# A change to a kernel

A Trainium2 kernel in raw Bass. Each change is traced through the code before it is run; then its result is given, and at the end why.

## The inputs

From the reference program:

~~~python
D_MODEL = 1024
BATCH = 1
SEQ = 256
DEPTH = 2
N_MIXERS = 2
N_GLA_LAYERS = (DEPTH + 1) // 2
N_SB_LAYERS = DEPTH // 2
D_FF = 2816
EPS = 1e-6
GLA_HEADS = 4
GLA_DK = D_MODEL // 2
GLA_DV = D_MODEL
GLA_HK = GLA_DK // GLA_HEADS
GLA_HV = GLA_DV // GLA_HEADS
GLA_GATE_RANK = 16
GLA_GATE_TAU = 16.0
GLA_CHUNK = 64
GLA_IN_COLS = GLA_DK + GLA_DK + GLA_DV + GLA_DV + GLA_GATE_RANK
SB_HEADS = 16
SB_HD = D_MODEL // SB_HEADS
SB_QBLOCK = 128
SB_IN_COLS = 3 * D_MODEL
DEPTH_2 = 1
D_MIX = D_MODEL
D_CONV = D_MIX // 2
D_ATTN = D_MIX - D_CONV
CONV_WIDTH = 3
CONV_GROUPS = 8
HEAD_DIM = 64
V_DIM = 2 * HEAD_DIM
N_HEADS = D_ATTN // V_DIM
Q_WIDTH = N_HEADS * 2 * HEAD_DIM
D_IN = 3 * D_CONV + 2 * Q_WIDTH + N_HEADS * V_DIM
Q_BLOCK = 128
N_EXPERT_GROUPS = 4
EXPERTS_PER_GROUP = 8
TOP_K = 2
D_EXPERT = D_MODEL // 2
_drawn_inputs = setup_inputs
def setup_inputs(seed=0):
    out = dict(first_inputs(seed))
    for name, value in second_inputs(seed + 1).items():
        if name != "x":
            out[name + "_2"] = value
    return out
def setup_inputs(seed=0):
    import zlib
    import numpy as np
    out = dict(_drawn_inputs(seed))
    spreads = {}
    factors = {'conv_out_g_2': 12.511,
     'q_norm_g_2': 4.094,
     'k_norm_g_2': 4.936,
     'lambda_k2_2': 3.907,
     'attn_subln_g_2': 13.408,
     'lambda_q1_2': 2.948,
     'ffn_norm_g_2': 5.352}
    for name, (base, spread) in spreads.items():
        noise = np.random.default_rng([zlib.crc32(name.encode()), seed]).standard_normal(out[name].shape)
        drawn = base * np.exp(spread * noise) if base else spread * noise
        out[name] = __import__('jax').numpy.asarray(drawn.astype(out[name].dtype))
    for name, factor in factors.items():
        out[name] = (out[name] * factor).astype(out[name].dtype)
    return out
~~~

## The kernel

This version passes the check below. Parts that the changes do not touch are left out, as marked.

~~~python
from contextlib import ExitStack
import numpy as np
import concourse.bass as bass
from concourse import mybir
F32 = mybir.dt.float32
F32R = mybir.dt.float32r
I32 = mybir.dt.int32
U32 = mybir.dt.uint32
ALU = mybir.AluOpType
ACT = mybir.ActivationFunctionType
AX = mybir.AxisListType.X
P = 128
TOKENS = 256
TT = TOKENS // P
D = 1024
KD = D // P
EPS = 1e-6
BANK = 512
SLOT = 2048
RING = 3
# ... lines 21 to 24 left out
IN_CHUNKS = 6
# ... lines 26 to 28 left out
GLA_HEADS, GLA_K, GLA_V, GLA_RANK = 4, 128, 256, 16
GLA_TAU = 16.0
GLA_COLS = IN_CHUNKS * BANK + GLA_RANK
# ... lines 32 to 62 left out
def build(nc, t, out):
    ctx = ExitStack()
    with ctx:
# ... lines 66 to 72 left out
        high = sb("high", [P, RING, SLOT], F32R)
# ... lines 74 to 78 left out
        hT_high, hT_low = (hT[:, i, :].rearrange("p (k n) -> p k n", k=KD) for i in range(2))
# ... lines 80 to 85 left out
        proj = sb("proj", [P, TT, GLA_COLS])
# ... lines 87 to 97 left out
        ident = sb("ident", [P, P])
# ... lines 99 to 105 left out
        gla_gain = sb("gla_gain", [P, GLA_V])
# ... lines 107 to 119 left out
        psum = ctx.enter_context(nc.psum_tensor("psum", [P, 8, BANK], F32))
        def banks(a, n=1):
            return psum[:, a:a + n, :].rearrange("p b n -> p (b n)")
# ... lines 123 to 132 left out
        rounded, split, used = sem("rounded"), sem("split"), sem("used")
# ... lines 134 to 140 left out
        x_half, x6_ready, squares, rstd_ready, h_ready = (sem(n) for n in ("x_half", "x6_ready", "squares", "rstd_ready",
# ... lines 142 to 144 left out
        turned, turn_high, turn_low = sem("turned"), sem("turn_high"), sem("turn_low")
# ... lines 146 to 149 left out
        block_summed, block_normed, block_silu, block_act, block_high = (
            sem("block_" + n) for n in ("summed", "normed", "silu", "act", "high"))
        in_first, in_copied = sem("in_first"), [sem("in_copied0"), sem("in_copied1")]
# ... lines 153 to 173 left out
        H_AT = {"gla": 0, "mix": 4, "n8": 7}
# ... lines 175 to 186 left out
        def round_piece(act, p, r=0):
# ... lines 188 to 190 left out
            act.activation(high[:, p % RING, :], raw_of(p), ACT.Copy).then_inc(rounded, 1)
# ... lines 192 to 195 left out
        def product(pe, psum_out, lhs_high, lhs_low, rhs_high, rhs_low, start, stop=False):
            pe.matmul(psum_out, lhs_high, rhs_high, start=start, stop=False, skip_group_check=True)
            pe.matmul(psum_out, lhs_high, rhs_low, start=False, stop=False, skip_group_check=True)
            return pe.matmul(psum_out, lhs_low, rhs_high, start=False, stop=stop, skip_group_check=True)
# ... lines 200 to 217 left out
        def four_k(buf, p):
            return buf[:, p % RING, :].rearrange("p (k n) -> p k n", k=4)
# ... lines 220 to 234 left out
        def in_loads(sp, name):
            for n in range(IN_CHUNKS):
# ... lines 237 to 256 left out
        def wait_x(eng, k, tt, j):
            if k == 0:
                eng.wait_ge(x_loaded[tt], 16)
            elif k == 7:
# ... lines 261 to 273 left out
        def root_act(act, k, tt=1):
# ... lines 275 to 277 left out
        def rstd_dve(dve, k, tt=1):
# ... lines 279 to 281 left out
        def have_rstd(eng, k, tt=1):
# ... lines 283 to 286 left out
        def normed_x(dve, k, tt):
# ... lines 288 to 291 left out
            dve.scalar_tensor_tensor(to[:, tt, :], x[:, tt, :], rstd[:, tt:tt + 1], gain[:, 0 if k == 6 else 1, :], ALU.mult,
                                     ALU.mult).then_inc(x6_ready if k == 6 else h_ready, 1)
        X_BANK = [(7, 1), (6, 3)]
        def x_turn_pe(pe, k, tt):
            for j in range(2):
                wait_x(pe, k, tt, j)
                for i in range(4):
                    kk = 4 * j + i
                    ins = pe.transpose(banks(X_BANK[tt][j])[:, i * P:(i + 1) * P], x[:, tt, kk * P:(kk + 1) * P], ident[:, :])
                ins.then_inc(turned, 1)
        def x_turn_act(act, k, tt):
            act.wait_ge(gainT_set, 1 if k == 0 else 2)
            for j in range(2):
                act.wait_ge(turned, 4 * TURN_OF_NORM[k] + 2 * tt + j + 1)
                for i in range(4):
                    kk = 4 * j + i
                    g_at = GAIN_AT[k] + kk
                    ins = act.activation(hT_high[:, kk, tt * P:(tt + 1) * P], banks(X_BANK[tt][j])[:, i * P:(i + 1) * P],
                                         ACT.Copy, scale=gainT[:, g_at:g_at + 1])
                ins.then_inc(turn_high, 1)
        def x_turn_dve(dve, k, tt):
            for j in range(2):
                dve.wait_ge(turn_high, 4 * TURN_OF_NORM[k] + 2 * tt + j + 1)
                for i in range(4):
                    kk, tok = 4 * j + i, slice(tt * P, (tt + 1) * P)
                    g_at = GAIN_AT[k] + kk
                    ins = dve.scalar_tensor_tensor(hT_low[:, kk, tok], banks(X_BANK[tt][j])[:, i * P:(i + 1) * P],
                                                   gainT[:, g_at:g_at + 1], hT_high[:, kk, tok].bitcast(F32), ALU.mult,
# ... lines 320 to 380 left out
        def gate_up_pe(pe, q, half, tt):
            for k in range(4):
                if isinstance(q, int) and q == 0 and tt == 0 and k == 2:
                    pe.wait_ge(split, 1)
                kk, tok = 4 * half + k, slice(tt * P, (tt + 1) * P)
                ins = product(pe, GU[tt], hT_high[:, kk, tok], hT_low[:, kk, tok], four_k(high, q)[:, k, :],
                              four_k(low, q)[:, k, :], start=kk == 0, stop=kk == KD - 1)
            if tt == 1:
                ins.then_inc(used, 1)
            elif half == 1:
                ins.then_inc(gu_first, 1)
        def gate_up_turned_pe(pe, q, half, c):
            def block(k, i):
                cols = slice(i * CHUNK + c * P, i * CHUNK + (c + 1) * P)
                return four_k(high, q)[:, k, cols], four_k(low, q)[:, k, cols], BLOCK[c][:, i * BANK:(i + 1) * BANK]
            for k in range(4):
                kk = 4 * half + k
                both_parts = hT[:, :, kk * TOKENS:(kk + 1) * TOKENS]
                for i in range(2):
                    w_high, _, to = block(k, i)
                    pe.matmul(to.rearrange("p (o n) -> p o n", o=2), w_high, both_parts, start=kk == 0, stop=False,
                              skip_group_check=True)
            for k in range(4):
                kk = 4 * half + k
                for i in range(2):
                    _, w_low, to = block(k, i)
                    ins = pe.matmul(to[:, 0:TOKENS], w_low, hT_high[:, kk, :], start=False, stop=kk == KD - 1,
                                    skip_group_check=True)
            return ins
        def act_turn_pe(pe, count, tiles=(0, 1), to=TURN_A):
            for tt in tiles:
                pe.wait_ge(act_ready, count + tt + 1 - 2)
                for k in range(2):
                    ins = pe.transpose(to[:, k * TOKENS + tt * P:k * TOKENS + (tt + 1) * P],
                                       act_tok[:, tt, k * P:(k + 1) * P], ident[:, :])
            ins.then_inc(a_turned, 1)
        def down_product(pe, p, tt, k, n, start):
            tok, cols = slice(tt * P, (tt + 1) * P), slice(n * BANK, (n + 1) * BANK)
            return product(pe, Y[tt][:, cols], aT_high[:, k, tok], aT_low[:, k, tok], two_k(high, p)[:, k, cols],
                           two_k(low, p)[:, k, cols], start=start)
        def down_tile(pe, p, tt, start=False):
# ... lines 422 to 434 left out
        def ffn_pe(pe, i, k, k_next):
            b, done, a_done = FIRST_PIECE[f"ffn{i}"], N_CHUNKS * i, AS * i
            def chunk(c, m, start=False):
                at = 3 * m
                pe.wait_ge(split, b + at + 3 + scales_with(c, 3))
                for n in (1, 0) if m == 0 else (0, 1):
                    if m:
                        pe.wait_ge(block_summed, scales_with(c, 2) + (BLOCKS * i + 2 * (m - 1) + n + 1))
                    elif n == 0:
# ... lines 444 to 446 left out
                if m == 0:
                    act_turn_pe(pe, 4 * i + 2, to=FIRST_TURN)
                    have_rstd(pe, k)
                    for tt in range(TT):
                        ins = pe.matmul(ROOT_ROWS[:, tt * P:(tt + 1) * P], rstd[:, tt:tt + 1].to_broadcast([P, P]),
                                        ident[:, :], start=True, stop=True, skip_group_check=True)
# ... lines 453 to 471 left out
            if i == 0:
                pe.wait_ge(rows_loaded, 16 * len(gain_rows))
                n = 3 * FIRST_ROWS
                pe.transpose(GAIN_ROWS[:, 0:n], later_gains, ident[0:n, 0:n]).then_inc(rows_turned, 1)
# ... lines 476 to 493 left out
            def last(p, tt, kk, n):
                return down_product(pe, p, tt, kk, n, False)
# ... lines 496 to 501 left out
        def gate_act(act, tt, counter, value):
            act.wait_ge(counter, value)
            act.activation(gate[:, tt, :], GU[tt][:, 0:CHUNK], ACT.Silu, scale=rstd[:, tt:tt + 1]).then_inc(gate_ready, 1)
# ... lines 505 to 514 left out
        def ffn_act(act, i, k, k_next, aside=lambda: None):
            b, done, a_done = FIRST_PIECE[f"ffn{i}"], N_CHUNKS * i, AS * i
            def inner(number):
                act.wait_ge(a_turned, number)
                act.activation(flat(aT_high), FIRST_TURN, ACT.Copy).then_inc(a_high, 1)
            def inner_of(tt, number):
                act.wait_ge(a_turned, number)
                act.activation(inner_tile(aT_high, tt), turned_inner(tt), ACT.Copy).then_inc(a_high, 1)
            def block_silu_act(n, number):
                act.wait_ge(block_normed, number + n)
                act.activation(inner_sb[:, n, 0:TOKENS], inner_sb[:, n, 0:TOKENS], ACT.Silu).then_inc(block_silu, 1)
            def block_high_act(n, number):
                act.wait_ge(block_act, number + n)
                act.activation(aT_high[:, n, :], inner_sb[:, n, 0:TOKENS], ACT.Copy).then_inc(block_high, 1)
# ... lines 529 to 645 left out
        IN_DONE = {"gla_in": 0, "sb_in": IN_CHUNKS - 1, "mix_in": 2 * IN_CHUNKS - 1}
        def columns(name, n):
            c = {"gla_in": (0, 1, 4, 2, 3, 5), "mix_in": (3, 4, 0, 2, 1, 5)}.get(name, range(IN_CHUNKS))[n]
            return slice(c * BANK, (c + 1) * BANK)
        def in_quarters(pe, name, k_norm, after):
            b, done = FIRST_PIECE[name], IN_DONE[name]
            def quarter(n, half, tt):
                q, at = b + 2 * n + half, 2 * n + tt
                pe.wait_ge(split, q + 1)
                if half == 0 and at >= 3:
                    pe.wait_ge(in_copied[(at - 3) % 2], done + (at - 3) // 2 + 1)
                for k in range(4):
                    kk, tok = 4 * half + k, slice(tt * P, (tt + 1) * P)
                    ins = product(pe, banks(at % 3), hT_high[:, kk, tok], hT_low[:, kk, tok], four_k(high, q)[:, k, :],
                                  four_k(low, q)[:, k, :], start=kk == 0, stop=kk == KD - 1)
                if tt == 1:
                    ins.then_inc(used, 1)
                elif half == 1:
                    ins.then_inc(in_first, 1)
            first_products(pe, k_norm, lambda half, tt: quarter(0, half, tt))
            for n in range(1, IN_CHUNKS):
# ... lines 667 to 669 left out
        def out_pe(pe, name, k_next, front):
            b = FIRST_PIECE[name]
            def one(p, tt, k, n):
                j = p - b
                tok, cols = slice(tt * P, (tt + 1) * P), slice(n * BANK, (n + 1) * BANK)
                return product(pe, Y[tt][:, cols], hT_high[:, 2 * j + k, tok], hT_low[:, 2 * j + k, tok],
                               two_k(high, p)[:, k, cols], two_k(low, p)[:, k, cols], start=j == 0 and k == 0,
# ... lines 677 to 718 left out
        gdiff = area.take(1024)
        geq, gek = square[:, 0:512], square[:, 512:1024]
        gqs = [area.take(512) for _ in range(2)]
        gks = [area.take(1024) for _ in range(2)]
        gscore = area.take(1024)
        gcross = area.take(512)
        grankT = area.take(TOKENS)
        grows = area.take(TOKENS)
        glogsig = area.take(1024)
        gabs, glog = gks[0], gks[1]
        STEPS = [0, P] + LEVELS
        G_Q, G_K, G_RANK = banks(3, 2), banks(5, 2), TURN_X[0:GLA_RANK, 0:TOKENS]
        G_ROWS = TURN_X[:, TOKENS:2 * TOKENS]
        G_OUT = [banks(3, 2), banks(5, 2)]
        G_H_BANK = [[7, 3], [4, 5]]
        gdiff_q = [gdiff[:, 0:512], gate[:, :, :].rearrange("p a n -> p (a n)")]
        gdiff_k = [gdiff[:, 512:1024], act_tok[:, :, :].rearrange("p a n -> p (a n)")]
        def pairs(v, B):
            return v.rearrange("p (m n) -> p m n", n=2 * B)
        def of_head(v, hd):
            return v[:, hd * TOKENS:(hd + 1) * TOKENS]
        def gate_z(hd):
# ... lines 741 to 747 stand in the diff
                pe.wait_ge(small_low, 1)
                for k in range(KD):
                    ins = product(pe, G_RANK, gkw_high[:, k, :], gkw_low[:, k, :], hT_high[:, k, :], hT_low[:, k, :],
                                  start=k == 0, stop=k == KD - 1)
                ins.then_inc(g["rank"], 1)
                have_rstd(pe, 1)
                for tt in range(TT):
                    ins = pe.matmul(G_ROWS[:, tt * P:(tt + 1) * P], rstd[:, tt:tt + 1].to_broadcast([P, P]), ident[:, :],
                                    start=True, stop=True, skip_group_check=True)
                ins.then_inc(g["rows"], 1)
            def turn_q():
                for c in in_copied:
                    pe.wait_ge(c, 1)
                for hd in range(GLA_HEADS):
                    for tt in range(TT):
                        ins = pe.transpose(of_head(G_Q, hd)[:, tt * P:(tt + 1) * P], proj[:, tt, hd * P:(hd + 1) * P], ident[:, :])
                ins.then_inc(g["qT"], 1)
            def logits():
                pe.wait_ge(g["rankT_sb"], 1)
                for hd in range(GLA_HEADS):
# ... lines 768 to 770 left out
            def k_piece(half):
                q = b + 2 + half
                pe.wait_ge(split, q + 1)
                for hd in range(GLA_HEADS):
                    for k in range(4):
                        kk, cols = 4 * half + k, slice(hd * P, (hd + 1) * P)
                        ins = product(pe, of_head(G_K, hd), four_k(high, q)[:, k, cols], four_k(low, q)[:, k, cols],
                                      hT_high[:, kk, :], hT_low[:, kk, :], start=kk == 0 and hd % 2 == 0, stop=kk == KD - 1)
                ins.then_inc(used, 1)
            def scores(n):
                B = STEPS[n]
                if n:
                    pe.wait_ge(g["scaled"], n)
                    q, k = gqs[n % 2], gks[n % 2]
# ... lines 785 to 791 left out
                for hd in range(GLA_HEADS):
# ... lines 793 to 802 left out
            def outs(tt):
                pe.wait_ge(g["kept"], len(STEPS) - 1)
                pe.wait_ge(g["cross"], 1)
                for c in in_copied:
                    pe.wait_ge(c, 4)
                for hd in range(GLA_HEADS):
                    v = slice(1024 + hd * GLA_V, 1024 + (hd + 1) * GLA_V)
                    diag = of_head(gscore, hd)[:, tt * P:(tt + 1) * P]
                    to = of_head(G_OUT[tt], hd)
                    ins = pe.matmul(to, diag, proj[:, tt, v], start=hd % 2 == 0, stop=tt == 0, skip_group_check=True)
                    if tt:
                        ins = pe.matmul(to, gcross[:, hd * P:(hd + 1) * P], proj[:, 0, v], start=False, stop=True,
                                        skip_group_check=True)
                ins.then_inc(g["out"], 1)
            def quarter(n, half, tt):
                q, at = b + 2 * n + half, 2 * (n - 1 if n else 0) + tt
                pe.wait_ge(split, q + 1)
                if half == 0 and at == 2:
                    pe.wait_ge(g["z_read"], 2)
                if half == 0 and at >= 3:
                    pe.wait_ge(in_copied[(at - 3) % 2], (at - 3) // 2 + 1)
                for k in range(4):
                    kk, tok = 4 * half + k, slice(tt * P, (tt + 1) * P)
                    ins = product(pe, banks(at % 3), hT_high[:, kk, tok], hT_low[:, kk, tok], four_k(high, q)[:, k, :],
                                  four_k(low, q)[:, k, :], start=kk == 0, stop=kk == KD - 1)
                if tt == 1:
# ... lines 829 to 858 stand in the diff
                products(0, 1)
                products(1, 0)
                for tt in range(TT):
                    turn_half(tt, 1)
                products(1, 1)
                pe.wait_ge(turn_low, 4 * GLA_TURN + 4)
            out_pe(pe, "gla_out", 2, front)
        def gla_act(act, step):
            b = FIRST_PIECE["gla_in"]
            def piece(i):
                round_piece(act, b + i)
            def copied(n, tt, func):
                m = n - 1 if n else 0
                if tt == 0:
                    act.wait_ge(in_first, m + 1)
                else:
# ... lines 875 to 883 stand in the diff
                    ins = act.activation(of_head(gabs, hd), gate_z(hd), ACT.Abs, bias=bgk[:, hd:hd + 1])
                ins.then_inc(g["z_read"], 1)
                act.wait_ge(g["z_read"], 1)
                step(act.activation(gabs, gabs, ACT.Exp, scale=-1.0))
                act.activation(glog, gabs, ACT.Ln, bias=ones[:, 0:1]).then_inc(g["ln"], 1)
            def turned_q():
                act.wait_ge(g["qT"], 1)
                act.activation(gq, G_Q, ACT.Copy, scale=float(GLA_K) ** -0.5).then_inc(g["q_sb"], 1)
            def decays(n):
                act.wait_ge(g["diff"], n + 1)
                if n:
                    act.wait_ge(g["scaled"], n)
                act.activation(geq, gdiff_q[n % 2], ACT.Exp, scale=1.0 / GLA_TAU)
                act.activation(gek, gdiff_k[n % 2], ACT.Exp, scale=-1.0 / GLA_TAU).then_inc(g["decay"], 1)
            def cross_scores():
                act.wait_ge(g["scores"], 2)
                act.activation(gcross, score_bank(1), ACT.Copy).then_inc(g["cross"], 1)
            def out_squares(tt):
                act.wait_ge(g["out"], tt + 1)
                if tt:
                    act.wait_ge(g["summed"], tt)
                act.activation(square[:, :], G_OUT[tt], ACT.Square).then_inc(g["sq"], 1)
            def out_roots(tt):
                act.wait_ge(g["summed"], tt + 1)
                act.activation(stat[:, 16 + 4 * tt:20 + 4 * tt], stat[:, 8 + 4 * tt:12 + 4 * tt], ACT.Sqrt, scale=1.0 / GLA_V,
                               bias=eps[:, :]).then_inc(g["roots"], 1)
            def high_half(tt, j):
                act.wait_ge(turned, 4 * GLA_TURN + 2 * j + tt + 1)
                act.activation(turn_bank(hT_high, tt, j), banks(G_H_BANK[j][tt]).rearrange("p (k n) -> p k n", n=P),
                               ACT.Copy).then_inc(turn_high, 1)
            have_rstd(act, 1)
# ... lines 915 to 955 stand in the diff
            out_act(act, "gla_out", 2)
        def gla_dve(dve, step):
            b = FIRST_PIECE["gla_in"]
            def piece(i):
                split_piece(dve, b + i)
            def ranks():
                dve.wait_ge(g["rows"], 1)
# ... lines 963 to 965 left out
                dve.tensor_tensor(grankT[0:GLA_RANK, :], G_RANK, grows[0:GLA_RANK, :], ALU.mult).then_inc(g["rankT_sb"], 1)
            def min_part():
                dve.wait_ge(g["z_read"], 1)
                for hd in range(GLA_HEADS):
                    ins = dve.tensor_scalar(of_head(glogsig, hd), gate_z(hd), bgk[:, hd:hd + 1], 0.0, ALU.add, ALU.min)
                ins.then_inc(g["z_read"], 1)
            def summed_logs():
# ... lines 973 to 980 stand in the diff
            def turned_k():
                dve.wait_ge(used, b + 4)
                dve.tensor_tensor(gk.rearrange("p (h n) -> p h n", n=TOKENS), G_K.rearrange("p (h n) -> p h n", n=TOKENS),
                                  grows.rearrange("p (o n) -> p o n", o=1).to_broadcast([P, GLA_HEADS, TOKENS]),
                                  ALU.mult).then_inc(g["k_sb"], 1)
            def diff(n):
                B = STEPS[n + 1]
# ... lines 988 to 990 left out
                boundary = v[:, :, B - 1:B].to_broadcast([P, TT * GLA_HEADS * P // (2 * B), B])
# ... lines 992 to 995 left out
            def scaled(n):
                B = STEPS[n + 1]
                dve.wait_ge(g["decay"], n + 1)
                if n >= 2:
                    dve.wait_ge(g["scores"], n)
                w = {"n": B}
                to = (n + 1) % 2
                dve.tensor_tensor(gqs[to].rearrange("p (m n) -> p m n", **w), pairs(gq, B)[:, :, B:2 * B],
                                  geq.rearrange("p (m n) -> p m n", **w), ALU.mult)
                dve.tensor_tensor(pairs(gks[to], B)[:, :, 0:B], pairs(gk, B)[:, :, 0:B],
                                  gek.rearrange("p (m n) -> p m n", **w), ALU.mult).then_inc(g["scaled"], 1)
            def keep(n):
                if n >= 2:
                    dve.wait_ge(g["kept"], n - 1)
                dve.wait_ge(g["scores"], n + 1)
                B = STEPS[n]
                blocks = 2 * GLA_HEADS
                if B:
                    mask = pairs(levels[:, LEVELS.index(B), :].bitcast(I32), B)[:, :, B:2 * B]
                    mask = mask.rearrange("p (o m) n -> p o m n", o=1).to_broadcast([P, blocks, P // (2 * B), B])
                    to = gscore.rearrange("p (o m n) -> p o m n", o=blocks, n=2 * B)[:, :, :, B:2 * B]
                    src = score_bank(n).rearrange("p (o m n) -> p o m n", o=blocks, n=B)
                else:
                    mask = ident[:, :].bitcast(I32).rearrange("p (o n) -> p o n", o=1).to_broadcast([P, blocks, P])
                    to, src = (v.rearrange("p (b n) -> p b n", n=P) for v in (gscore, score_bank(0)))
                dve.copy_predicated(to, mask, src).then_inc(g["kept"], 1)
            def inverse(tt):
                sums, root, inv = (stat[:, a + 4 * tt:a + 4 * tt + 4] for a in (8, 16, 24))
                dve.wait_ge(g["sq"], tt + 1)
                dve.tensor_reduce(sums, square[:, :].rearrange("p (a b) -> p a b", b=GLA_V), AX, ALU.add).then_inc(g["summed"], 1)
                dve.wait_ge(g["roots"], tt + 1)
                step(dve.reciprocal(inv, root))
            def normed(tt, hd, by):
                c = slice(hd * GLA_V, (hd + 1) * GLA_V)
                return dve.scalar_tensor_tensor(h[:, tt, c], of_head(G_OUT[tt], hd), stat[:, 24 + 4 * tt + hd:25 + 4 * tt + hd],
                                                by, ALU.mult, ALU.mult)
            def low_half(tt, j):
                dve.wait_ge(turn_high, 4 * GLA_TURN + 2 * j + tt + 1)
                dve.tensor_tensor(turn_bank(hT_low, tt, j), banks(G_H_BANK[j][tt]).rearrange("p (k n) -> p k n", n=P),
                                  turn_bank(hT_high, tt, j).bitcast(F32), ALU.subtract).then_inc(turn_low, 1)
            have_rstd(dve, 1)
            piece(2)
            piece(3)
            ranks()
# ... lines 1040 to 1048 stand in the diff
            scaled(0)
            diff(2)
            piece(6)
# ... lines 1052 to 1097 stand in the diff
                dve.tensor_tensor(v, v, proj[:, tt, 2560:3072], ALU.mult).then_inc(h_ready, 1)
            piece(14)
            for tt in range(TT):
                low_half(tt, 1)
            out_dve(dve, "gla_out", 2)
        area = Area()
        sq_T, sk_T = area.take(2048), area.take(2048)
        UNIT_COLS = UNIT * HEAD_COLS
        ssp = [area.take(UNIT_COLS) for _ in range(2)]
        sw = [area.take(UNIT_COLS) for _ in range(6)] + [proj[:, tt, 0:UNIT_COLS] for tt in range(TT)]
# ... lines 1108 to 1118 left out
        def turn_columns(pe, dst, off, tiles, signal):
            for k in range(tiles):
                for tt in range(TT):
                    ins = pe.transpose(dst[:, k * TOKENS + tt * P:k * TOKENS + (tt + 1) * P],
                                       proj[:, tt, off + k * P:off + (k + 1) * P], ident[:, :])
# ... lines 1124 to 1126 left out
        def sb_pe(pe):
            done = IN_DONE["sb_in"]
            def turn_q(n):
                for c in in_copied:
# ... lines 1131 to 1161 left out
            def outs(j):
                pe.wait_ge(s["w"], SB_UNITS if j else 2)
                for c in in_copied:
                    pe.wait_ge(c, done + (5 if j < 2 else 6))
                dst = banks(OUT_BANK[j])
                for i in range(2):
                    u = 2 * j + i
                    w = by_head(sw[u])
                    for late in range(2):
                        for a in range(UNIT):
                            v = proj[:, late, SB_V + (UNIT * u + a) * SB_HD:SB_V + (UNIT * u + a + 1) * SB_HD]
                            at = i * TOKENS
                            to = dst[a * SB_HD:(a + 1) * SB_HD, at + late * P:at + TOKENS]
                            src = w[:, a, TOKENS:HEAD_COLS] if late else w[:, a, 0:TOKENS]
                            ins = pe.matmul(to, v, src, start=i == 0 and not late, stop=bool(late), skip_group_check=True)
                ins.then_inc(turned, 1)
            def after(n, r):
                if 1 <= n <= SB_QK_CHUNKS:
                    if r == 0:
                        turn_q(n - 1)
                    elif r == 1:
# ... lines 1183 to 1187 left out
                if n == IN_CHUNKS - 1 and r == 2:
                    outs(0)
            in_quarters(pe, "sb_in", 4, after)
            for j in range(1, OUT_PIECES):
                outs(j)
# ... lines 1193 to 1199 left out
        def sb_act(act, step):
            b, done = FIRST_PIECE["sb_in"], IN_DONE["sb_in"]
            def turned_q(n):
                act.wait_ge(s["qT"], n + 1)
                act.activation(sq_T[:, turned_cols(n)], TURN_X, ACT.Copy, scale=float(SB_HD) ** -0.5).then_inc(s["q_sb"], 1)
# ... lines 1205 to 1215 left out
            for n in range(IN_CHUNKS):
                round_piece(act, b + 2 * n + 2)
                if 1 <= n <= SB_QK_CHUNKS:
                    turned_q(n - 1)
# ... lines 1220 to 1227 left out
                act.activation(proj[:, 0, n * BANK:(n + 1) * BANK], banks((2 * n) % 3), ACT.Copy,
                               scale=rstd[:, 0:1]).then_inc(in_copied[0], 1)
# ... lines 1230 to 1232 left out
            for j in range(OUT_PIECES):
                act.wait_ge(turned, 4 * SB_TURN + j + 1)
                act.activation(flat(hT_high)[:, turned_cols(j)], banks(OUT_BANK[j]), ACT.Copy).then_inc(turn_high, 1)
            round_piece(act, FIRST_PIECE["sb_out"] + 2)
            out_act(act, "sb_out", 5)
        def sb_dve(dve, step):
# ... lines 1239 to 1252 left out
            for n in range(IN_CHUNKS):
# ... lines 1254 to 1260 left out
                dve.tensor_scalar(proj[:, 1, n * BANK:(n + 1) * BANK], banks((2 * n + 1) % 3), rstd[:, 1:2], None,
                                  ALU.mult).then_inc(in_copied[1], 1)
# ... lines 1263 to 1266 left out
            for j in range(OUT_PIECES):
                dve.wait_ge(turn_high, 4 * SB_TURN + j + 1)
                dve.tensor_tensor(flat(hT_low)[:, turned_cols(j)], banks(OUT_BANK[j]),
                                  flat(hT_high)[:, turned_cols(j)].bitcast(F32), ALU.subtract).then_inc(turn_low, 1)
# ... lines 1271 to 1294 left out
        def head_stat(hd, which):
            at = 576 + 16 * hd + 4 * ("top", "bias", "sum", "inverse").index(which)
            return params[:, at:at + 4]
        def out_stat(tt, which):
            at = 640 + 12 * tt + 4 * ("sum", "root", "inverse").index(which)
            return params[:, at:at + 4]
        MIX_LOADS = 11
        def both(off, n):
            return proj[:, :, off:off + n]
# ... lines 1304 to 1308 left out
        def mix_pe(pe):
# ... lines 1310 to 1327 left out
            def turn_a(hd):
# ... lines 1329 to 1331 left out
                for j in range(3):
                    ins = pe.transpose(TURN_X[:, j * P:(j + 1) * P], ma[hd % 2][:, j * P:(j + 1) * P], ident[:, :])
                ins.then_inc(m["aT"], 1)
            def after(n, r):
# ... lines 1336 to 1338 left out
                elif at == 10:
                    turn_qk(1)
                elif at == 12:
                    dots(0)
                elif at == 13:
                    dots(1)
                elif at == 15:
                    turn_a(0)
                    dots(2)
                elif at == 16:
                    turn_a(1)
                    dots(3)
                elif at == 19:
                    turn_a(2)
                elif at == 20:
                    turn_a(3)
            def turn_half(tt, j):
                dst = banks((ATTN_BANK if j else CONV_BANK)[tt])
                for i in range(4):
                    ins = pe.transpose(dst[:, i * P:(i + 1) * P], h[:, tt, (4 * j + i) * P:(4 * j + i + 1) * P], ident[:, :])
                ins.then_inc(turned, 1)
            def outs(tt):
                pe.wait_ge(in_copied[tt], done + IN_CHUNKS)
                pe.wait_ge(m["aT_sb"], DA_HEADS)
                dst = banks(ATTN_BANK[tt])
                for hd in range(DA_HEADS):
                    a, col = maT[hd], slice(hd * DA_V, (hd + 1) * DA_V)
                    v0, v1 = (proj[:, i, VV + hd * DA_V:VV + (hd + 1) * DA_V] for i in range(TT))
                    if tt == 0:
                        ins = pe.matmul(dst[:, col], a[:, 0:P], v0, start=hd == 0, stop=True, skip_group_check=True)
                    else:
                        pe.matmul(dst[:, col], a[:, P:2 * P], v0, start=hd == 0, stop=False, skip_group_check=True)
                        ins = pe.matmul(dst[:, col], a[:, 2 * P:], v1, start=False, stop=True, skip_group_check=True)
                ins.then_inc(m["out"], 1)
            in_quarters(pe, "mix_in", 7, after)
            def front(products):
                outs(0)
                outs(1)
                pe.wait_ge(h_ready, H_AT["mix"] + 1)
                for tt in range(TT):
                    turn_half(tt, 0)
# ... lines 1380 to 1384 left out
                for tt in range(TT):
                    pe.wait_ge(h_ready, H_AT["mix"] + 2 + tt)
                    turn_half(tt, 1)
# ... lines 1388 to 1390 left out
        def mix_act(act, step):
            b, done = FIRST_PIECE["mix_in"], IN_DONE["mix_in"]
            def copies(n):
                act.wait_ge(in_first, done + n + 1)
                act.activation(proj[:, 0, columns("mix_in", n)], banks((2 * n) % 3), ACT.Copy,
                               scale=rstd[:, 0:1]).then_inc(in_copied[0], 1)
                act.wait_ge(used, b + 2 * n + 2)
                act.activation(proj[:, 1, columns("mix_in", n)], banks((2 * n + 1) % 3), ACT.Copy,
                               scale=rstd[:, 1:2]).then_inc(in_copied[1], 1)
            def qk_root(i):
                for c in in_copied:
# ... lines 1402 to 1408 left out
            def turned_qk(i):
# ... lines 1410 to 1412 left out
                act.activation((mqT, mkT)[i], banks(3 + 2 * i, 2), ACT.Copy, scale=(q_gain, k_gain)[i]).then_inc(m["qk_sb"], 1)
# ... lines 1414 to 1423 left out
            def turned_a(hd):
                act.wait_ge(m["aT"], hd + 1)
                act.activation(maT[hd], TURN_X[:, 0:HEAD], ACT.Copy).then_inc(m["aT_sb"], 1)
            def piece(i):
                round_piece(act, b + i)
# ... lines 1429 to 1433 left out
            def high_half(tt, j, number):
                act.wait_ge(turned, 4 * MIX_TURN + number)
                act.activation(turn_bank(hT_high, tt, j), banks((ATTN_BANK if j else CONV_BANK)[tt]).rearrange(
                    "p (k n) -> p k n", n=P), ACT.Copy).then_inc(turn_high, 1)
# ... lines 1438 to 1471 left out
            for tt in range(TT):
                high_half(tt, 0, tt + 1)
# ... lines 1474 to 1480 left out
            for tt in range(TT):
                high_half(tt, 1, tt + 3)
            out_act(act, "mix_out", 8)
        def mix_dve(dve, step):
            b, done = FIRST_PIECE["mix_in"], IN_DONE["mix_in"]
            def piece(i):
                split_piece(dve, b + i)
# ... lines 1488 to 1513 left out
            def weights(hd):
                inverse = head_stat(hd, "inverse")
                dve.wait_ge(m["exp"], hd + 1)
                step(dve.reciprocal(inverse, head_stat(hd, "sum")))
                second_inverse = inverse.rearrange("p (a c) -> p a c", c=2)[:, :, 1]
# ... lines 1519 to 1522 left out
                for tt, lo, hi in parts:
                    second = mexp[hd % 2][:, HEAD + lo:HEAD + hi]
                    ins = dve.tensor_scalar(second, second, inverse[:, 2 * tt + 1:2 * tt + 2], None, ALU.mult)
                step(ins)
                for tt, lo, hi in parts:
                    second = mexp[hd % 2][:, HEAD + lo:HEAD + hi]
                    ins = dve.scalar_tensor_tensor(ma[hd % 2][:, lo:hi], mexp[hd % 2][:, lo:hi], inverse[:, 2 * tt:2 * tt + 1],
# ... lines 1530 to 1537 left out
            def conv():
# ... lines 1539 to 1544 left out
                for c in in_copied:
                    dve.wait_ge(c, done + 5)
                dve.tensor_tensor(acc, acc, both(BG, D_CONV), ALU.mult).then_inc(m["conv"], 1)
            def conv_norm():
# ... lines 1549 to 1559 left out
                dve.tensor_tensor(v, v, r, ALU.mult).then_inc(h_ready, 1)
            def low_half(tt, j, number):
                dve.wait_ge(turn_high, 4 * MIX_TURN + number)
                dve.tensor_tensor(turn_bank(hT_low, tt, j), banks((ATTN_BANK if j else CONV_BANK)[tt]).rearrange(
                    "p (k n) -> p k n", n=P), turn_bank(hT_high, tt, j).bitcast(F32), ALU.subtract).then_inc(turn_low, 1)
# ... lines 1565 to 1581 left out
            for c in in_copied:
# ... lines 1583 to 1595 left out
            for tt in range(TT):
                low_half(tt, 0, tt + 1)
            piece(13)
            for tt in range(TT):
# ... lines 1600 to 1604 left out
                step(dve.reciprocal(out_stat(tt, "inverse"), out_stat(tt, "root")))
# ... lines 1606 to 1610 left out
                ins.then_inc(h_ready, 1)
# ... lines 1612 to 1628 left out
        def mix_conv_pool(pool, step):
# ... lines 1630 to 1636 left out
            for i in range(2):
                n = i + 1
                for r in range(n):
                    pool.dma_start(shifted[i][r:r + 1, D_CONV:2 * D_CONV],
                                   proj[P - n + r:P - n + r + 1, 0, XC:XC + D_CONV]).then_inc(m["shifted"], 16)
# ... lines 1642 to 1809 left out
        def route_pe(pe):
            n = GROUPS + EXPERTS
            def products(half, tt):
                for k in range(4 * half, 4 * half + 4):
                    tok = slice(tt * P, (tt + 1) * P)
# ... lines 1815 to 1859 left out
        def moe_sp(sp):
            sp.wait_ge(h_ready, H_AT["n8"])
# ... lines 1862 to 1894 left out
        def moe_pe(pe):
# ... lines 1896 to 1911 left out
            def gate_up(j, b):
                for half in range(2):
# ... lines 1914 to 1918 left out
                    for k in range(4):
                        kk = 4 * half + k
# ... lines 1921 to 1926 left out
            def turn_inner(j, b):
                pe.wait_ge(e["act"], at(b, TILES, j + 1))
                pe.transpose(ITEM_AT, item_act, ident[:, :]).then_inc(e["a_turned"], 1)
# ... lines 1930 to 1967 left out
            pe.wait_ge(h_ready, H_AT["n8"] + TT)
# ... lines 1969 to 1973 left out
        def moe_act(act):
# ... lines 1975 to 1984 left out
            def rows(i):
                for half in range(2):
                    c = slice(half * BANK, (half + 1) * BANK)
                    act.wait_ge(e["x_turned"], i * 2 + (half + 1))
                    act.activation(batch_x.rearrange("p k n -> p (k n)")[:, c], BATCH_X[:, c], ACT.Copy).then_inc(e["x_sb"], 1)
            def silu(j, b):
                act.wait_ge(pair_used, b * PER_BATCH + (3 * j + 2))
                act.activation(item_gate, ITEM_GU[:, 0:P], ACT.Silu).then_inc(e["silu"], 1)
# ... lines 1993 to 2056 left out
        def _(pool):
# ... lines 2058 to 2073 left out
            pool.dma_start(gla_gain[:, :], t["gla_o_norm"][0].partition_broadcast(P)).then_inc(small_loaded, 16)
# ... lines 2075 to 2101 left out
        def _(act):
# ... lines 2103 to 2116 left out
            act.activation(high[:, 0, first_half], raw[:, 0, first_half], ACT.Copy).then_inc(first_rounded, 1)
            act.activation(high[:, 0, SLOT // 2:], raw[:, 0, SLOT // 2:], ACT.Copy).then_inc(rounded, 1)
# ... lines 2119 to 2123 left out
            def small_weights():
                act.wait_ge(small_loaded, 96)
                act.activation(router_high, router[:, :, :], ACT.Copy)
                act.activation(flat(gkw_high), flat(gkw), ACT.Copy).then_inc(small_high, 1)
# ... lines 2128 to 2173 left out
        def _(pe):
# ... lines 2175 to 2177 left out
            pe.transpose(TURN_A[:, 0:FIRST_ROWS], first_gains, ident[0:FIRST_ROWS, 0:FIRST_ROWS]).then_inc(rows_turned, 1)
# ... lines 2179 to 2206 left out
~~~

## The check

Each version is built for the chip and then run in the instruction-level simulator with its race detector on. The run must end, and the outputs must be finite and agree with the reference within bounds. A version can fail by a data race, a semaphore race, a deadlock, NaN or inf, wrong values, a read of memory that it has not written, or a refusal by the build. The simulator fills memory that was never written with NaN and refuses most reads of bytes that still belong to an earlier tile.

## Change 1, to the kernel above

~~~diff
--- before.py
+++ after.py
@@ -741,7 +741,7 @@
             return banks((7, 2)[hd // 2])[:, (hd % 2) * TOKENS:(hd % 2 + 1) * TOKENS]
         def score_bank(n):
             return {0: banks(3, 2), 1: banks(5)}.get(n, banks(6 + n % 2))
-        STEP_AT = {9: 0, 10: 1, 11: 2, 12: 3, 14: 4, 15: 5, 17: 6, 18: 7, 20: 8}
+        STEP_AT = {8: 0, 9: 1, 10: 2, 11: 3, 12: 4, 13: 5, 14: 6, 16: 7, 17: 8}
         def gla_pe(pe):
             b = FIRST_PIECE["gla_in"]
             def rank():
@@ -829,30 +829,31 @@
                     ins.then_inc(used, 1)
                 elif half == 1:
                     ins.then_inc(in_first, 1)
+            def turn_half(tt, j):
+                pe.wait_ge(h_ready, H_AT["gla"] + 2 * j + tt + 1)
+                dst = banks(G_H_BANK[j][tt])
+                for i in range(4):
+                    ins = pe.transpose(dst[:, i * P:(i + 1) * P], h[:, tt, (4 * j + i) * P:(4 * j + i + 1) * P], ident[:, :])
+                ins.then_inc(turned, 1)
             pe.wait_ge(consts, 2)
             first_products(pe, 1, lambda half, tt: quarter(0, half, tt))
             rank()
-            k_piece(0)
             turn_q()
             logits()
-            k_piece(1)
+            for half in range(2):
+                k_piece(half)
             for n in range(2, IN_CHUNKS):
                 for r in range(4):
                     quarter(n, r // 2, r % 2)
                     at = 4 * n + r
                     if at in STEP_AT:
                         scores(STEP_AT[at])
-                    elif at in (21, 22):
-                        outs(at - 21)
-            def turn_half(tt, j):
-                pe.wait_ge(h_ready, H_AT["gla"] + 2 * j + tt + 1)
-                dst = banks(G_H_BANK[j][tt])
-                for i in range(4):
-                    ins = pe.transpose(dst[:, i * P:(i + 1) * P], h[:, tt, (4 * j + i) * P:(4 * j + i + 1) * P], ident[:, :])
-                ins.then_inc(turned, 1)
+                    elif at in (20, 21):
+                        outs(at - 20)
+                    elif at == 22:
+                        turn_half(0, 0)
             def front(products):
-                for tt in range(TT):
-                    turn_half(tt, 0)
+                turn_half(1, 0)
                 pe.wait_ge(turn_low, 4 * GLA_TURN + 1)
                 products(0, 0)
                 pe.wait_ge(turn_low, 4 * GLA_TURN + 2)
@@ -875,9 +876,6 @@
                     act.wait_ge(used, b + 2 * n + 2)
                 act.activation(proj[:, tt, columns("gla_in", n)], banks((2 * m + tt) % 3), func,
                                scale=rstd[:, tt:tt + 1]).then_inc(in_copied[tt], 1)
-            def both_copied(n):
-                for tt in range(TT):
-                    copied(n, tt, ACT.Copy)
             def log_part():
                 act.wait_ge(g["z"], 1)
                 for hd in range(GLA_HEADS):
@@ -915,41 +913,46 @@
             act.preload_act_table_set("natural_log_exp_and_others")
             piece(2)
             piece(3)
-            both_copied(0)
+            for tt in range(TT):
+                copied(0, tt, ACT.Copy)
             piece(4)
+            turned_q()
             log_part()
-            turned_q()
             piece(5)
             decays(0)
             piece(6)
             decays(1)
-            both_copied(2)
+            decays(2)
             piece(7)
             cross_scores()
-            decays(2)
+            decays(3)
+            copied(2, 0, ACT.Copy)
+            decays(4)
+            copied(2, 1, ACT.Copy)
             piece(8)
-            decays(3)
-            both_copied(3)
+            decays(5)
+            decays(6)
             piece(9)
-            decays(4)
-            decays(5)
+            decays(7)
+            copied(3, 0, ACT.Copy)
+            copied(3, 1, ACT.Copy)
             piece(10)
-            decays(6)
-            both_copied(4)
-            piece(11)
-            decays(7)
-            piece(12)
             for tt in range(TT):
                 v = proj[:, tt, 2048:2560]
                 act.activation(v, v, ACT.Silu).then_inc(g["silu"], 1)
+            piece(11)
+            for tt in range(TT):
+                copied(4, tt, ACT.Copy)
+            piece(12)
+            out_squares(0)
+            out_roots(0)
             piece(13)
-            for tt in range(TT):
-                out_squares(tt)
-                out_roots(tt)
-            for tt in range(TT):
-                copied(5, tt, ACT.Silu)
-            for tt in range(TT):
-                high_half(tt, 0)
+            out_squares(1)
+            out_roots(1)
+            high_half(0, 0)
+            copied(5, 0, ACT.Silu)
+            high_half(1, 0)
+            copied(5, 1, ACT.Silu)
             piece(14)
             for tt in range(TT):
                 high_half(tt, 1)
@@ -973,8 +976,6 @@
                 dve.wait_ge(g["z_read"], 2)
                 dve.wait_ge(g["ln"], 1)
                 step(dve.tensor_tensor(glogsig, glogsig, glog, ALU.subtract))
-                for i in range(2):
-                    dve.memset(gks[i], 0.0)
                 for hd in range(GLA_HEADS):
                     ins = dve.tensor_tensor_scan(of_head(gb, hd), ones[:, :], of_head(glogsig, hd), 0.0, ALU.mult, ALU.add)
                 step(ins)
@@ -1040,9 +1041,9 @@
             piece(4)
             min_part()
             summed_logs()
-            piece(5)
             diff(0)
             diff(1)
+            piece(5)
             turned_k()
             dve.wait_ge(g["q_sb"], 1)
             dve.wait_ge(g["k_sb"], 1)
@@ -1052,46 +1053,51 @@
             keep(0)
             scaled(1)
             diff(3)
+            scaled(2)
             piece(7)
-            scaled(2)
             diff(4)
             keep(2)
-            piece(8)
             scaled(3)
             diff(5)
             keep(3)
             scaled(4)
             diff(6)
+            piece(8)
             keep(4)
-            piece(9)
             scaled(5)
             diff(7)
             keep(5)
-            piece(10)
             scaled(6)
+            piece(9)
             keep(6)
             scaled(7)
+            piece(10)
             keep(7)
-            piece(11)
-            keep(8)
-            piece(12)
             gains = gla_gain[:, :].rearrange("p (o n) -> p o n", o=1).to_broadcast([P, 2, GLA_V])
             for tt in range(TT):
                 dve.wait_ge(g["silu"], tt + 1)
                 v = proj[:, tt, 2048:2560].rearrange("p (o n) -> p o n", n=GLA_V)
                 ins = dve.tensor_tensor(v, v, gains, ALU.mult)
             step(ins)
-            for tt in range(TT):
-                inverse(tt)
-                for hd in range(2):
-                    ins = normed(tt, hd, proj[:, tt, 2048 + hd * GLA_V:2048 + (hd + 1) * GLA_V])
-                ins.then_inc(h_ready, 1)
-                for hd in range(2, GLA_HEADS):
-                    ins = normed(tt, hd, gla_gain[:, :])
+            keep(8)
+            piece(11)
+            piece(12)
+            inverse(0)
+            for hd in range(2):
+                ins = normed(0, hd, proj[:, 0, 2048 + hd * GLA_V:2048 + (hd + 1) * GLA_V])
+            ins.then_inc(h_ready, 1)
+            for hd in range(2, GLA_HEADS):
+                normed(0, hd, gla_gain[:, :])
+            piece(13)
+            inverse(1)
+            for hd in range(2):
+                ins = normed(1, hd, proj[:, 1, 2048 + hd * GLA_V:2048 + (hd + 1) * GLA_V])
+            ins.then_inc(h_ready, 1)
+            low_half(0, 0)
+            for hd in range(2, GLA_HEADS):
+                ins = normed(1, hd, gla_gain[:, :])
             step(ins)
-            piece(13)
-            for tt in range(TT):
-                low_half(tt, 0)
+            low_half(1, 0)
             for tt in range(TT):
                 v = h[:, tt, HALF_D:]
                 dve.wait_ge(in_copied[tt], IN_CHUNKS - 1)
~~~

### Trace

1. The hunks in order, with what each touches.
- STEP_AT: score steps 0..8 move to positions 8, 9, 10, 11, 12, 13, 14, 16, 17.
- gla_pe: `turn_half` is defined earlier. `turn_q` and `logits` precede both `k_piece`s. `outs` moves to positions 20 and 21, and `turn_half(0, 0)` (bank 7) to 22. Of its `turn_half(tt, 0)` loop, `front` keeps only `turn_half(1, 0)` (bank 3).
- gla_act: `both_copied` is dropped. `turned_q` precedes `log_part`, and decays, copies, Silu and squares are reordered. `high_half(0, 0)` now precedes `copied(5, 0)`, and `high_half(1, 0)` precedes `copied(5, 1)`.
- summed_logs: the memset of `gks` is removed.
- gla_dve: pieces move among diff/scaled/keep. The gain multiply precedes `keep(8)`, `inverse`/`normed` are split per tile, and `low_half(0, 0)` precedes `normed(1, 2..3)`.

2. Does removing the memset leave bytes unwritten? `gabs, glog = gks[0], gks[1]`. ACT writes all 1024 columns of each (Abs and Exp, then Ln), and DVE waits on `g["ln"]`. `scaled(0)` (B=128) then fills the first halves of `gks[1]`, and `scaled(1)` (B=64) those of `gks[0]`. The rest is finite leftovers, not NaN.

3. Can those leftovers reach a result? The score output is copied by `copy_predicated(to, mask, src)` under a level mask. Before the change, keys of other pairs were already nonzero, so the mask has to exclude them. It also cannot include a query's own diagonal, or `keep(0)`'s work would have been overwritten by zero. The mask contents and the score matmuls are left out; what is printed fits masks that select first-half keys only. Step 1 (B=128) is copied unmasked into `gcross`, sized for 128 keys per head, which suits tile-0 keys only. No fault appears here.

4. Early PE order. `turn_q` needs both `in_copied` ≥ 1; ACT does `copied(0, ·)` after used 2. `logits` needs `rankT_sb`, which follows DVE pieces 2 and 3, and PE has already run `rank()`. `k_piece(0)` needs split 3, already given. ACT `piece(5)` reuses slot 2 and so needs piece 2 used, which `k_piece(0)` provides without ACT's help. No cycle.

5. First score trips. Position 8: `quarter(2,0,0)` has at=2, bank 2, and waits for z_read 2. Scores(0) needs q and k, and DVE reaches `turned_k` after `piece(5)`, whose rounding comes before `decays(0)`. Position 9: at=3, bank 0, `in_copied[0]` ≥ 1. Scores(1) needs scaled 1. DVE `piece(6)` pairs with ACT `piece(6)` ahead of `decays(1)`. `scaled(2)` needs decay 3 and scores 2; `decays(2)` needs diff 3 and scaled 2. All arrive.

6. Middle trip. Position 13: at=5 needs `in_copied[0]` ≥ 2, given by `copied(2, 0)` once in_first is 2 at position 10. `decays(5)` needs diff 6 and scaled 5; DVE has issued both before waiting on `piece(8)`, rounded just before. `piece(9)` needs piece 6 used, position 13. `decays(7)` needs diff 8 and scaled 7, neither behind DVE `piece(10)`. The chain moves.

7. Late trip. Position 17: at=7 needs `in_copied[0]` ≥ 3, from `copied(3, 0)`. Scores(8) needs scaled 8. The kept total is 8 (steps 0 and 2..8), the value `outs` awaits, with copies at 4. Position 20 releases `out_squares(0)`, then roots, inverse(0) and h_ready 1. Position 22 therefore gets its h_ready, and bank 7 was last read by `keep(7)`, earlier on DVE. No deadlock so far.

8. ACT Silu over 2048:2560 reads what `copied(2, 1)` wrote. ACT is strict FIFO, and between them `decays(6)` waits for scaled 6, which DVE gives only after decay 6, signalled by `decays(5)`, itself later than the copy. That closes the read-after-write.

9. `high_half(0, 0)` may write hT_high while PE runs `quarter(5,1,1)`. That quarter reads kk 4..7, tokens 128..255; the half writes the transposes of kk 0..3 for tile 0. The ranges are disjoint (`turn_bank` is left out, its arguments say this).

10. Which reads gate the output product? The final quarters have at=8 and at=9, so banks 2 and 0. They are read by `copied(5, 0)` and `copied(5, 1)`. Earlier, both ACT copies preceded `high_half(0, 0)`, so `turn_low` +1 implied both reads were over. Now ACT runs high_half(0,0), copied(5,0), high_half(1,0), copied(5,1). `low_half(0, 0)` needs only turn_high +1. PE then passes `pe.wait_ge(turn_low, 4 * GLA_TURN + 1)` and issues `products(0, 0)` with a start into `Y[0]`.

11. Where is `Y[0]`? Its definition is left out, but the passing order restricts it. It is two contiguous banks, and while Y accumulates, banks 4 and 5 receive `turn_half(·, 1)` and bank 3 holds `turn_half(1, 0)`. That leaves (0,1), (1,2) or (6,7).
- With (0,1), bank 0 is still owed to `copied(5, 1)`.
- With (1,2), bank 2 is owed to `copied(5, 0)`.
- With (6,7), bank 6 is `G_OUT[1]` for heads 2 and 3, which `normed(1, 2..3)` reads after `low_half(0, 0)` on DVE.
The X_BANK pair (7,1) of tile 0, used while Y[1] may still be pending, points to Y[1] = (2,3) and Y[0] = (0,1).

12. Does another wait order it? `turn_half(1, 0)` waits h_ready 2, and DVE reaches that without any wait on the fifth copies. Its `in_copied[tt]` wait comes after `low_half(1, 0)`. Split of piece 12 is earlier still. The body of `out_pe` is partly left out, so a wait there is not excluded, but the printed front has none. The "PSUM — Partial Sum Buffer" page of the Trainium skill says a TensorE write and a ScalarE or VectorE access of one bank and quadrant must be kept apart by semaphore; here the start write would also overwrite values not yet copied.

13. Bank 2, if in Y[1], is safe: `turn_low` +2 follows `high_half(1, 0)`, which follows `copied(5, 0)` on ACT's FIFO. Only the first product is exposed.

14. Weighing: the waits traced close without deadlock, and the removed memset looks harmless. The fault met is the first output product against a pending PSUM read, in every placement of `Y[0]` that the printed lines permit. The forecast is a data race, with doubt left only for unseen waits in `out_pe`.

Verdict before the run: it fails with a data race (chance of passing: 27 in 100).

### Result

The version failed with a data race.

~~~text
PsumBankConflict: PSUM bank conflict (core 0): Activation READ(psum) and the earlier PE WRITE(psum) both use PSUM bank 0, partitions 0-31, and nothing orders them: the earlier instruction is PE instruction #1451 and engine Activation is only synchronized with PE instructions through #1442.
Prior Instruction I-4242 :  PE Matmult out=[dt.float32@psum_set:[[4096, 128], [1, 512]]] in=[dt.float32r@high_set+1024:[[6144, 128], [1, 512]], dt.float32r@hT_set+2304:[[4096, 128], [1, 128]]] start_tensor_calc=False stop_tensor_calc=False tile_size=(128, 128) tile_position=(0, 0) 
Current Instruction I-1044 : ACT Activation wait:S[used]>=45 out=[dt.float32@proj_set+5648:[[6176, 128], [1, 512]]] in=[dt.float32@psum_set:[[4096, 128], [1, 512]], 0, dt.float32@rstd_set+1:[[2, 128], [1, 1]], 0] func=ActivationFunctionType.Silu  update:S[in_copied1]++1
~~~

## Trying a fix

Steps 10 and 11, in the (0,1) placement: PE #1451 is `products(0, 0)` starting on bank 0; the ACT read, `proj_set+5648` (tile 1, column 2560), is `copied(5, 1)`. PE must wait for that copy, whose in-order ACT queue also covers `copied(5, 0)`, keeping the new ACT order.

~~~diff
--- before.py
+++ after.py
@@ -855,4 +855,5 @@
             def front(products):
                 turn_half(1, 0)
+                pe.wait_ge(in_copied[1], IN_CHUNKS - 1)
                 pe.wait_ge(turn_low, 4 * GLA_TURN + 1)
                 products(0, 0)
~~~

`copied` runs for chunks 0, 2, 3, 4 and 5, so its fifth signal is `copied(5, 1)`, and `IN_CHUNKS - 1` is 5. PE has already issued the last quarter and `turn_half(1, 0)`, which are what `copied(5, 1)` and the `high_half(1, 0)` before it on ACT need, so no cycle appears. `products(0, 1)` stays behind `turn_low` +2. The remaining risk is another conflict hidden later, in left-out lines. Chance of passing: 88 in 100.

The patched version passed the check.

The run confirms the added wait: the conflict is gone and no second fault shows; the patched version was not run on a chip. It cures the fault by supplying the missing order. It gives up the overlap of the first output product with `high_half(1, 0)` and `copied(5, 1)`. "PE #1451 is `products(0, 0)`" is loose: #1451 is one matmul of it, with `start_tensor_calc=False`, and that body is partly left out.

## Why change 1 failed

The rule is the message's and the PSUM page's: two engines on one bank and quadrant need an ordering. Before the change, ACT issued both copies of chunk 5 ahead of both high halves, so the wait for `turn_low` +1 covered them. A chip could go wrong here too (not run): a collision, or a start write that destroys values not yet copied.

The trace in hindsight. The forecast was right. Steps 10 to 12 decided it: `turn_low` +1 no longer implies that `copied(5, 1)` has been done.

Step 11 rested on a left-out definition. The message settles that the n = 0 columns of `Y[0]` lie in bank 0; the second bank and `Y[1]` stay inferred. Step 12's doubt about an unseen wait in `out_pe` is settled: nothing orders the pair.

Step 13's "Only the first product is exposed" is unproved: the printed `front` also issues `products(1, 0)`, apparently tile 0 again, with no wait of its own that covers `copied(5, 1)`. The wait added in the patched version stands ahead of it and covers it too. Step 4 is wrong in a detail: `copied(0, 0)` waits for `in_first`, and only `copied(0, 1)` waits for `used`; its finding of no cycle stands. Step 3 rested partly on left-out masks and score matmuls; the patched version also runs without the memset, which supports steps 2 and 3 in the simulator. Step 7's kept total (8) and copies (4) hold.

To carry over. When reads of PSUM are moved later on their engine, past the instruction whose semaphore lets TensorE go on, check every bank that TensorE writes next, with a start or without, against the reads that neither that semaphore nor another wait still covers.
